# A change to a kernel

A Trainium2 kernel in raw Bass. Each change is traced through the code before it is run; then its result is given, and at the end why.

## The inputs

From the reference program:

~~~python
D_MODEL = 1024
BATCH = 1
SEQ = 1024
DEPTH = 1
DEC_BATCH = 8
DEC_SEQ = 8
PAST_LEN = 8192
PAGE_SIZE = 128
HEAD_DIM = 64
N_HEADS_A = D_MODEL // 128
WIDTH_A = N_HEADS_A * HEAD_DIM
WIDTH_B = D_MODEL - WIDTH_A
MIX_WIDTH = WIDTH_A + WIDTH_B
DILATED_BRANCHES = ((128, 1), (512, 4), (2048, 16))
WIN_MAX = 2048
CONV_WIDTH = 31
D_FF = 2816
N_MEM = 256
N_HEADS_X = 4
HEAD_DIM_X = D_MODEL // N_HEADS_X
EPS = 1e-6
kernel_name = 'hybrid_dilated_conformer_decoder_step'
_drawn_inputs = setup_inputs
def setup_inputs(seed: int = 0) -> dict:
    key = jax.random.key(seed)
    ks = iter(jax.random.split(key, 48))
    nrm = lambda shape, scale: jax.random.normal(next(ks), shape, jnp.float32) * scale
    gain = lambda shape: 1.0 + nrm(shape, 0.02)
    w_buf = min(WIN_MAX, PAST_LEN)
    L = DEPTH
    return {
        'x_prompt': nrm((BATCH, SEQ, D_MODEL), 1.0),
        'x_sample': nrm((DEC_BATCH, DEC_SEQ, D_MODEL), 1.0),
        'mem_prompt': nrm((BATCH, N_MEM, D_MODEL), 1.0),
        'cache_win_k': nrm((L, DEC_BATCH, w_buf, N_HEADS_A, HEAD_DIM), 1.0),
        'cache_win_v': nrm((L, DEC_BATCH, w_buf, N_HEADS_A, HEAD_DIM), 1.0),
        'cache_conv': nrm((L, DEC_BATCH, CONV_WIDTH - 1, WIDTH_B), 0.5),
        'cache_mem_k': nrm((L, DEC_BATCH, N_MEM, N_HEADS_X, HEAD_DIM_X), 1.0),
        'cache_mem_v': nrm((L, DEC_BATCH, N_MEM, N_HEADS_X, HEAD_DIM_X), 1.0),
        'ffn1_norm': gain((L, D_MODEL)),
        'ffn1_gate': nrm((L, D_MODEL, D_FF), D_MODEL ** -0.5),
        'ffn1_up': nrm((L, D_MODEL, D_FF), D_MODEL ** -0.5),
        'ffn1_down': nrm((L, D_FF, D_MODEL), D_FF ** -0.5),
        'mix_norm': gain((L, D_MODEL)),
        'w_in': nrm((L, D_MODEL, 3 * WIDTH_A + 2 * WIDTH_B), D_MODEL ** -0.5),
        'conv_w': nrm((L, CONV_WIDTH, WIDTH_B), CONV_WIDTH ** -0.5),
        'conv_b': nrm((L, WIDTH_B), 0.02),
        'conv_ln_g': gain((L, WIDTH_B)),
        'conv_ln_b': nrm((L, WIDTH_B), 0.02),
        'w_out': nrm((L, MIX_WIDTH, D_MODEL), MIX_WIDTH ** -0.5),
        'xattn_norm': gain((L, D_MODEL)),
        'mem_norm': gain((L, D_MODEL)),
        'w_cq': nrm((L, D_MODEL, N_HEADS_X * HEAD_DIM_X), D_MODEL ** -0.5),
        'w_ck': nrm((L, D_MODEL, N_HEADS_X * HEAD_DIM_X), D_MODEL ** -0.5),
        'w_cv': nrm((L, D_MODEL, N_HEADS_X * HEAD_DIM_X), D_MODEL ** -0.5),
        'w_co': nrm((L, N_HEADS_X * HEAD_DIM_X, D_MODEL), (N_HEADS_X * HEAD_DIM_X) ** -0.5),
        'ffn2_norm': gain((L, D_MODEL)),
        'ffn2_gate': nrm((L, D_MODEL, D_FF), D_MODEL ** -0.5),
        'ffn2_up': nrm((L, D_MODEL, D_FF), D_MODEL ** -0.5),
        'ffn2_down': nrm((L, D_FF, D_MODEL), D_FF ** -0.5),
        'final_norm': gain((D_MODEL,)),
    }
def setup_inputs(seed=0):
    import zlib
    import numpy as np
    out = dict(_drawn_inputs(seed))
    spreads = {}
    factors = {'ffn1_norm': 6.81,
     'mix_norm': 2.694,
     'conv_b': 3.682,
     'conv_ln_g': 50.52,
     'conv_ln_b': 59.304,
     'xattn_norm': 23.089,
     'mem_norm': 8.644,
     'ffn2_norm': 26.368,
     'final_norm': 25.104,
     'cache_win_k': 2.756,
     'cache_win_v': 3.339}
    for name, (base, spread) in spreads.items():
        noise = np.random.default_rng([zlib.crc32(name.encode()), seed]).standard_normal(out[name].shape)
        drawn = base * np.exp(spread * noise) if base else spread * noise
        out[name] = __import__('jax').numpy.asarray(drawn.astype(out[name].dtype))
    for name, factor in factors.items():
        out[name] = (out[name] * factor).astype(out[name].dtype)
    return out
~~~

## The kernel

This version passes the check below. Parts that the changes do not touch are left out, as marked.

~~~python
from collections import defaultdict
from contextlib import ExitStack
import concourse.bass as bass
import numpy as np
from concourse import mybir
F32 = mybir.dt.float32
F32R = mybir.dt.float32r
ALU = mybir.AluOpType
ACT = mybir.ActivationFunctionType
AX = mybir.AxisListType
P = 128
D = 1024
KT = D // P
SEQ, NB, TS = 1024, 8, 8
TSAMP = NB * TS
T = SEQ + TSAMP
CHUNKS = [(0, 384), (384, 384), (768, T - 768)]
NC = len(CHUNKS)
DFF = 2816
FG = DFF // (2 * P)
H, HD = 8, 64
WA = H * HD
CT = WA // P
CONVW = 31
# ... lines 25 to 33 left out
QT = SEQ // P
MT = NMEM // P
SLOTS = 4
# ... lines 37 to 42 left out
DIL = 4
# ... lines 44 to 46 left out
FAR = P // DIL
BW = FAR * (QT - 2) + 2 * P
# ... lines 49 to 77 left out
def decoder_layer(nc, I, O):
    ctx = ExitStack()
    def sem(name):
        return ctx.enter_context(nc.semaphore(name))
    def alloc(stack, name, shape, dt=F32):
        return stack.enter_context(nc.sbuf_tensor(name, shape, dt))
    z = nc.dram_tensor("z_scratch", (20 * P, T), F32).ap()
    zx = nc.dram_tensor("zx_scratch", (KT * P, T), F32).ap()
    mix = nc.dram_tensor("mix_scratch", (KT * P, T), F32).ap()
# ... lines 87 to 92 left out
    ident = alloc(ctx, "ident", [P, P])
    ones = alloc(ctx, "ones", [P, P])
    vecs = alloc(ctx, "vecs", [P, 61])
# ... lines 96 to 98 left out
    V_CB, V_LG, V_LB = 48, 52, 56
# ... lines 100 to 105 left out
    with ExitStack() as g:
# ... lines 107 to 149 left out
        with ExitStack() as f:
            Us = alloc(f, "Us", [P, CT, NB, PAD + TS])
            U = alloc(f, "U", [P, CT, T])
            ya = alloc(f, "ya", [P, CT, T])
            with ExitStack() as q:
                cc_in = alloc(q, "cc_in", [4 * PAD, 2, WA])
            stage3 = alloc(f, "stage3", [P, 2, T])
            with ExitStack() as q:
# ... lines 158 to 160 left out
            with ExitStack() as q:
                tapped = alloc(q, "tapped", [P, 2, CONVW, TSAMP])
            sq_ln = alloc(f, "sq_ln", [P, CT, T - 768])
# ... lines 164 to 166 left out
    with ExitStack() as g:
        ucs = alloc(g, "ucs", [4 * PAD, 3, WA])
    ahead = ExitStack()
    sbias = alloc(ahead, "sbias", [P, NKEY])
    Qall = alloc(ahead, "Qall", [P, CT, TSAMP])
    Kall = alloc(ahead, "Kall", [P, CT, TSAMP])
# ... lines 173 to 195 stand in the diff
        Kc = alloc(g, "Kc", [P, 6, 512])
        Kt = alloc(g, "Kt", [P, CT, SQ * TS])
        Ss = alloc(g, "Ss", [P, NKEY])
        halves = alloc(g, "halves", [P, H * TS])
        sstat = alloc(g, "sstat", [P, 8])
        mix0 = alloc(g, "mix0", [P, MIX0])
        Vw = alloc(g, "Vw", [P, 2, OB + RB, WA])
        oS = alloc(g, "oS", [P, CT, NB, TS])
        PTs = alloc(g, "PTs", [P, HB + 1, P])
        OV = alloc(g, "OV", [P, WA])
    ahead.close()
    with ExitStack() as g:
        xq.append(alloc(g, "xq1", [P, 2, SEQ]))
        xo = alloc(g, "xo", [P, 2, 2, SEQ])
# ... lines 210 to 215 left out
        cq = alloc(g, "cq", [P, KT, TSAMP])
        below = alloc(g, "below", [P, GAP + 2 * KT * T - 6 * SEQ - 4 * KT * NMEM - 6 * NMEM - 20 - KT * (4 * HX * TS + TSAMP)])
# ... lines 218 to 230 left out
    ps = ctx.enter_context(nc.psum_tensor("ps", [P, 8, 512], F32))
# ... lines 232 to 235 left out
    unit_done = sem("unit_done")
    met = sem("met")
    phase_end = sem("phase_end")
    OUT = O
# ... lines 240 to 243 left out
    UNIT = {}
# ... lines 245 to 248 left out
    COL = UNIT
# ... lines 250 to 268 left out
    S = {n: Sems(n) for n in ("st", "mk", "conv", "pa", "sa", "xa", "xs")}
# ... lines 270 to 284 left out
    shared, base = {}, defaultdict(int)
# ... lines 286 to 290 left out
        S[n] = Sems("g", shared, base)
# ... lines 292 to 305 left out
    win_s = {n: OUT[f"new_win_{n}_sample"].rearrange("o b t h e -> (o b t) (h e)") for n in "kv"}
# ... lines 307 to 310 left out
    WN, WP = len(wsteps), len(wsteps) // 2
# ... lines 312 to 388 left out
    def arrive(eng):
        eng.drain().then_inc(phase_end, 1)
    def barrier(eng, n):
        eng.drain().then_inc(phase_end, 1)
        eng.wait_ge(phase_end, 3 * n)
    @block.sync
    def _(sp):
        def load_unit(parity, split_needed, src, dst=None):
            sp.wait_ge(w_split, split_needed)
            sp.dma_start(raw[:, parity] if dst is None else dst, src).then_inc(raw_full[parity], 16)
        def ffn_loads(name, s):
# ... lines 400 to 417 left out
            def rest(i):
# ... lines 419 to 422 left out
                for w in range(2):
                    for q, need in ((2, 5), (3, 6), (0, 0), (1, 7)):
                        if need:
                            sp.wait_ge(s["lo"], i * NS + (lo + NP + 7 * w + need))
                        else:
                            sp.wait_ge(s["mix"], i * 8 + (mix_ + 4 * w + 4))
# ... lines 429 to 475 left out
        for name, c0, n in rows:
# ... lines 477 to 485 left out
        sp.dma_start(cc_in[:], cache_conv).then_inc(S["conv"]["cc_in"], 16)
        sp.wait_ge(N1["lo"], N1.base["lo"] + NP + NS * REST)
        in_loads()
        A, NM = S["pa"], S["nm"]
        def load_pair(i, p):
            for dst, r0 in ((qT, 0), (kTp, CT), (vT, 2 * CT)):
                sp.dma_start(dst[:, p], z[(2 * i + r0 + p) * P:(2 * i + r0 + p + 1) * P, 0:SEQ]
                             ).then_inc(A[f"in{p}"], 16)
# ... lines 494 to 508 stand in the diff
            for p in range(2):
                sp.wait_ge(A["s_full"], i * WN + WP * (p + 1))
                load_pair(i, p)
                sp.wait_ge(A["s_free"], i * (2 * WN) + 2 * WP * (p + 1))
                load_bias(i, p)
        first_loads("w_out")
        B = S["sa"]
        sp.wait_ge(S["conv"]["ucst"], 32)
        sp.dma_start(sbias[:], I["sample_bias"]).then_inc(B["bias"], 16)
        for dst, r0 in ((Qall, 0), (Kall, CT)):
            sp.dma_start(dst[:], z[r0 * P:(r0 + CT) * P, SEQ:T].rearrange("(k p) t -> p k t", p=P)
                         ).then_inc(B["qk_in"], 16)
        def load_rows(dst, n, b, done):
            c = win_c[n][bass.ds(b, 1), :, :].rearrange("b w e -> (b w) e")
            old = c[0:OLD, :].rearrange("(n g s r) e -> n g s (r e)", g=32, s=8, r=2)
            for n_ in range(OB // 2):
                sp.dma_start(dst[:, 2 * n_:2 * n_ + 2, :], old[n_, :, 0:4]).then_inc(done, 16)
            sp.dma_start(dst[:, OB:OB + RB, :], c[OLD:WBUF, :].rearrange("(p r) e -> p r e", r=RB)).then_inc(done, 16)
        def load_keys(b, slot):
            load_rows(Kw[slot], "k", b, B[f"k{slot}"])
        def load_values(b, slot, row):
            sp.wait_ge(B["v_used"], b + 1)
            load_rows(Vw[:, slot], "v", b, B[f"v{slot}"])
            sp.dma_start(Vn[:, slot], win_s["v"][bass.ds(row, TS), :]).then_inc(B[f"v{slot}"], 16)
        load_keys(0, 0)
        sp.wait_ge(phase_end, 3 * 5)
        sp.wait_ge(A["kst"], 32 * (H // 2) + 32)
        for p in range(2):
            sp.wait_ge(A[f"ost{p}"], 16 * (H // 4) + 16)
# ... lines 538 to 551 left out
        sp.wait_ge(B["o_free"], 1 + 2 * NB)
# ... lines 553 to 572 left out
        sp.wait_ge(phase_end, 3 * 8)
# ... lines 574 to 586 left out
        sp.dma_start(cq[:], zx[:, SEQ:T].rearrange("(k p) t -> p k t", p=P)).then_inc(Y["q_in"], 16)
# ... lines 588 to 623 left out
        for t in range(QT + 1):
            n = P if t < QT else TSAMP
            sp.wait_ge(F["tok"], F.base["tok"] + 2 * (t + 1))
            dst = yp[t * P:t * P + n, :] if t < QT else OUT["y_sample"].rearrange("b t d -> (b t) d")
            sp.dma_start(dst, ytok[0:n, t, :]).then_inc(F["out0"], 16)
        sp.wait_ge(F["out0"], F.base["out0"] + 16 * (QT + 1))
    @block.gpsimd
    def _(pool):
        pool.memset(ident[:], 0.0).then_inc(setup_done, 1)
# ... lines 633 to 646 left out
        def ffn_split(name, s):
# ... lines 648 to 652 left out
            for n in range(NP):
                q = n % 4 if n < 8 else (0, 2, 1, 3)[n - 8]
                pool.wait_ge(s[f"in{q}"], s.base[f"in{q}"] + 16 * (n // 4 + 1))
                if n < RING:
                    pool.wait_ge(unit_done, UNIT[name] + n // 2 + 1)
# ... lines 658 to 660 left out
            def rest(i):
# ... lines 662 to 675 left out
                def add(w, j, out, a, b, op):
                    pool.tensor_tensor(out, a, b, op).then_inc(s["mix"], 1)
                    pool.wait_ge(s["mix"], i * 8 + (mix_ + 4 * w + j + 1))
# ... lines 679 to 696 left out
                for n, q in enumerate((0, 2, 1, 3)):
# ... lines 698 to 701 left out
        def col_split(name, n, first=0, hi_here=True):
            u0, c0 = UNIT[name] + first, COL[name] + first
            with pool.Fori(0, n // 4) as i:
                for j in range(4):
# ... lines 706 to 711 left out
                    split(j % 2, i * 32 + 16 * ((u0 + j) // 2 + 1), i * 4 + (u0 + j), unit_hi(j), unit_lo(j),
                          unit_done, i * 4 + (c0 + j + 1), hi_here)
        def sort_classes():
            A = S["pa"]
            for i in range(H // 4):
                for p in range(2):
# ... lines 718 to 730 stand in the diff
        for name, n in plan:
            if name == "w_out":
                sort_classes()
# ... lines 734 to 738 left out
    def _(pe):
        pe.sem_inc(unit_done, SLOTS)
# ... lines 741 to 748 left out
        def norm(s, chunks, sqt):
            for c, (c0, n) in enumerate(chunks):
                for k in range(KT):
                    pe.wait_ge(s["sq"], s.base["sq"] + c * KT + k + 1)
                    pe.matmul(ps[:, 5 + c, 0:n], ones[:], sqt[:, k % 4, 0:n], start=(k == 0),
                              stop=(k == KT - 1)).then_inc(s["summed"], 1)
# ... lines 755 to 861 left out
        def proj(name, s, nunits, chunks, ah, al, h_need, beside_last=None):
            u0 = UNIT[name]
            nc_ = len(chunks)
            def four(i, beside=None):
                for w in range(4):
                    pe.wait_ge(w_split, i * 4 + (u0 + w + 3))
                    for c, (c0, n) in enumerate(chunks):
# ... lines 869 to 876 left out
                        mm.then_inc(s["part"] if c < nc_ - 1 else unit_done, 1)
# ... lines 878 to 886 left out
        def out_proj(name, s, sn):
            u0 = UNIT[name]
            def row_sum(c):
# ... lines 890 to 893 left out
                pe.matmul(ps[:, 5 + c, 0:n], ones[:], sq[:, j % 4, 0:n], start=False, stop=True
                          ).then_inc(sn["summed"], 1)
            for w in range(KT):
                pe.wait_ge(w_split, u0 + w + 3)
                for c, (c0, n) in enumerate(CHUNKS):
# ... lines 899 to 908 left out
                    mm.then_inc(s["part"] if c < NC - 1 else unit_done, 1)
            for c in range(1, NC):
                row_sum(c)
        def query_proj(s):
            u0 = UNIT["w_cq"]
            with pe.Fori(0, KT // 4) as i:
                for c, (c0, n) in enumerate(CHUNKS):
                    for w in range(4):
# ... lines 917 to 924 left out
                        mm.then_inc(s["part"] if c < NC - 1 else unit_done, 1)
        L, Z, C, M = S["load"], S["st"], S["conv"], S["mk"]
# ... lines 927 to 944 left out
        def spread(t):
            n, c = tile_rows(MT + t), t // 3
            pe.wait_ge(Z["diag"], t + 1)
            if t == 0:
                pe.wait_ge(L["vecs"], L.base["vecs"] + 2)
# ... lines 950 to 953 left out
        def kv_unit(u):
# ... lines 955 to 962 left out
            mm.then_inc(unit_done, 1)
        def kv_tokens(j):
# ... lines 965 to 967 left out
            for g_ in range(4):
# ... lines 969 to 974 left out
                mm.then_inc(M["tok_t"], 1)
# ... lines 976 to 1026 left out
        def ln_sums():
            N = S["ln"]
            for c, (c0, w) in enumerate(CHUNKS):
# ... lines 1030 to 1032 left out
                mm.then_inc(N["summed"], 1)
# ... lines 1034 to 1038 left out
        proj("w_in", S["nm"], 20, CHUNKS, hh, hl, lambda c, k: KT * c + k + 1, beside_projection)
        arrive(pe)
        pe.wait_ge(S["ln"]["var"], S["ln"].base["var"] + NC)
        for k in range(CT):
            pe.wait_ge(C["ug"], k + 1)
            pe.transpose(ps[0:PAD, 4 + k, 0:P], U[:, k, SEQ:SEQ + PAD], ident[:])
            for a in range(2):
                mm = pe.transpose(ps[0:120, 4 + k, (a + 1) * P:(a + 2) * P], cct[:, k, a, :], ident[:])
            mm.then_inc(C["ut"], 1)
# ... lines 1048 to 1059 stand in the diff
            def tbank():
                b = 4 + tf[0] % 2
                pe.wait_ge(A["t_free"], i * WT + (tf[0] + 1))
                tf[0] += 1
                return b
            def tokens(src, p, half):
                b = tbank()
                for k in range(4):
                    mm = pe.transpose(ps[:, b, k * P:(k + 1) * P], src[:, p, (4 * half + k) * P:(4 * half + k + 1) * P],
                                      ident[:])
                mm.then_inc(A["t_full"], 1)
            def scores(n):
                p, t = wsteps[n]
                if n % WP == 0:
                    pe.wait_ge(A[f"in{p}"], i * 64 + 64)
                    pe.wait_ge(A["sorted"], i * 6 + (3 * p + 1))
                if t == 2:
                    pe.wait_ge(A["sorted"], i * 6 + (3 * p + 2))
# ... lines 1078 to 1090 stand in the diff
            def turn(n, h):
                p, t = wsteps[n]
                pe.wait_ge(A["e"], i * (2 * WN) + (2 * n + h + 1))
                b = tbank()
                for k, (c, w) in reversed(list(enumerate(sum(blocks(t), [])))):
                    mm = pe.transpose(ps[0:w, b, k * P:(k + 1) * P], Sb[:, n % 2, h, c:c + w], ident[:])
                mm.then_inc(A["t_full"], 1)
# ... lines 1098 to 1105 stand in the diff
                for k in range(len(whole)):
                    for h in range(2):
                        mm = pe.matmul(ps[:, 6 + n % 2, 64 * h:64 * h + 64], PT[:, n % 2, h, len(cuts) + k, :],
                                       vtok[:, p, t + 1 - len(whole) + k, 64 * h:64 * h + 64], start=(k == 0 and h == 0),
                                       stop=(k == len(whole) - 1 and not cuts), skip_group_check=True)
                for k, (c, w) in enumerate(cuts):
                    for h in range(2):
                        for r in range(DIL):
                            mm = pe.matmul(ps[FAR * r:FAR * (r + 1), 6 + n % 2, 64 * h:64 * h + 64],
                                           PT[0:w, n % 2, h, k, FAR * r:FAR * (r + 1)],
# ... lines 1116 to 1121 stand in the diff
                pe.transpose(ps[:, 6 + n % 2, P:2 * P], O2[:, n % 2].rearrange("p h e -> p (h e)"), ident[:]
                             ).then_inc(A["o_full"], 1)
            scores(0)
            for half in range(2):
                tokens(vT, 0, half)
# ... lines 1127 to 1132 stand in the diff
                        if kind == "f":
                            pe.wait_ge(A["sorted"], i * 6 + (3 * p_ + 3))
                        tokens({"f": vc, "v": vT, "k": kTp}[kind], p_, half)
# ... lines 1136 to 1148 left out
        for i in range(NB // SQ):
# ... lines 1150 to 1162 left out
            def scores(q, k):
                if q % 2 == 0 and k == 0:
                    pe.wait_ge(B["q"], i * (2 * H + 1) + H * (q // 2 + 1) + 1)
# ... lines 1166 to 1204 left out
            def turn_output(q):
                pe.wait_ge(B["ov"], i * SQ + (q + 1))
                pe.wait_ge(B["o_free"], i * (2 * SQ) + (2 * q + 1))
# ... lines 1208 to 1238 left out
        for i in range(HX // 2):
# ... lines 1240 to 1254 left out
            def xvalues(n):
                p, t = xsteps[n]
                pe.wait_ge(X["t_free"], i * XN + (n + 3))
                pe.wait_ge(X["o_free"], i * XN + (n + 1))
# ... lines 1259 to 1356 left out
    def _(act):
        def norm(s, chunks, src, sqt, rst, tbt, hit, split=True):
            for what, c, m in norm_order(len(chunks)):
                c0, n = chunks[c]
                if what == "sq":
                    j = c * KT + m
                    if j >= 4:
                        act.wait_ge(s["summed"], s.base["summed"] + j - 3)
# ... lines 1365 to 1372 left out
        def ffn(s):
            pg, pp, ad, sg, prod, hhi = (s.base[n] for n in ("gate", "pp", "part", "sg", "prod", "hhi"))
            pp += 28
            def turned(q):
                act.wait_ge(s["summed"], s.base["summed"] + q + 1)
# ... lines 1378 to 1385 left out
            def silu(j):
# ... lines 1387 to 1389 left out
                act.activation(gated[:, f, c0:c0 + n], ps[:, j % 4, 0:n], ACT.Silu).then_inc(s["sg"], 1)
# ... lines 1391 to 1411 left out
            def halved(i):
                def keep(w, m, dst, bank):
                    for c in range(2):
                        act.wait_ge(s["pp"], i * 28 + (pp + 14 * w + 2 * m + c + 1))
                        act.copy(part(dst, *((0, 0), (1, 1), (1, 0))[m], c), ps[:, bank + c, 0:CW]).then_inc(s["up"], 1)
                def silu_sum(n, f, t):
                    for c in range(2):
                        act.wait_ge(s["part"], i * 12 + (ad + 2 * n + c + 1))
                        act.activation(part(gated, f, t, c), part(gated, f, t, c), ACT.Silu).then_inc(s["sg"], 1)
# ... lines 1421 to 1430 left out
                for c in range(2):
                    act.wait_ge(s["pp"], i * 28 + (pp + 12 + c + 1))
                    act.activation(part(gated, 0, 1, c), ps[:, c, 0:CW], ACT.Silu).then_inc(s["sg"], 1)
# ... lines 1434 to 1442 left out
        def store_proj(name, s, stg, nunits, first, dst):
            with act.Fori(0, nunits // 4) as i:
                for w in range(4):
                    act.wait_ge(s[f"st{w % 2}"], s.base[f"st{w % 2}"] + i * 32 + 16 * (w // 2 + 1))
                    for c, (c0, n) in enumerate(CHUNKS):
# ... lines 1448 to 1450 left out
                        else:
                            act.wait_ge(unit_done, i * 4 + (SLOTS + COL[name] + first + w + 1))
                        act.copy(stg[:, w % 2, c0:c0 + n], ps[:, j % 4, 0:n]).then_inc(s["free"], 1)
                    act.wait_ge(s["free"], s.base["free"] + i * 12 + (4 + NC * (first + w + 1)))
                    act.dma_start(dst[bass.ds(i * (4 * P) + w * P, P), :], stg[:, w % 2, :]
                                  ).then_inc(s[f"st{w % 2}"], 16)
            for w in range(2):
                act.wait_ge(s[f"st{w}"], s.base[f"st{w}"] + 8 * nunits + 16)
        def gate_units(s):
            C = S["conv"]
            with act.Fori(0, CT // 2) as i:
                for w in range(4):
                    k = bass.ds(i * 2 + w // 2, 1)
                    for c, (c0, n) in enumerate(CHUNKS):
# ... lines 1465 to 1467 left out
                        else:
                            act.wait_ge(unit_done, i * 4 + (SLOTS + COL["w_in"] + w + 1))
# ... lines 1470 to 1479 left out
        def tap_samples(k):
            C = S["conv"]
# ... lines 1482 to 1484 left out
            for t in range(CONVW):
                out = tapped[:, k % 2, t, :].rearrange("p (b t) -> p b t", t=TS)
                if t == 0:
                    act.activation(out, Us[:, k, :, t:t + TS], ACT.Identity, scale=taps[:, k, t:t + 1],
                                   bias=vecs[:, V_CB + k:V_CB + k + 1]).then_inc(C["tapped"], 1)
# ... lines 1490 to 1492 left out
        def ln_squares():
            C, N = S["conv"], S["ln"]
            for c, (c0, n) in enumerate(CHUNKS):
                for k in range(CT):
                    act.wait_ge(C["xc"], c * CT + k + 1)
                    act.activation(square_home(c)[:, k, 0:n], ya[:, k, c0:c0 + n], ACT.Square).then_inc(N["sq"], 1)
        def ln_roots():
            C, N = S["conv"], S["ln"]
# ... lines 1501 to 1516 stand in the diff
                act.wait_ge(s[f"st{w % 2}"], s.base[f"st{w % 2}"] + 16 * (u // 2 + 1))
                for c, (c0, n) in enumerate(CHUNKS):
                    if c < NC - 1:
                        act.wait_ge(s["part"], s.base["part"] + 2 * (2 * CT + u) + c + 1)
# ... lines 1521 to 1526 stand in the diff
                    tap_samples(k)
                if u == 3 * CT - 3:
                    ln_squares()
                if u == 3 * CT - 2:
                    ln_roots()
        def split_input(s):
            for c, (c0, n) in enumerate(CHUNKS):
                kn = KT // len(MIX[c])
                for k in range(KT):
                    if k % kn == 0:
                        act.wait_ge(s[MIX[c][k // kn]], s.base[MIX[c][k // kn]] + 16)
                    if s is S["sc"] and c == NC - 1 and k == 0:
# ... lines 1539 to 1541 left out
        def out_norm(s, sn, beside_last=None):
            def square(j):
# ... lines 1544 to 1548 left out
                dst = sums[:, c, 0:n] if w == 0 else sq[:, j % 4, 0:n]
                act.activation(dst, x[:, w, c0:c0 + n], ACT.Square).then_inc(sn["sq"], 1)
# ... lines 1551 to 1553 left out
            for what, c, k in tail_order():
# ... lines 1555 to 1557 left out
                elif what == "root":
                    act.wait_ge(sn["summed"], sn.base["summed"] + c + 1)
# ... lines 1560 to 1567 left out
        def copy_queries(i, c):
            s, (c0, n) = S["nx"], CHUNKS[c]
            for w in range(4):
# ... lines 1571 to 1574 left out
                else:
                    act.wait_ge(unit_done, i * 4 + SLOTS + COL["w_cq"] + w + 1)
# ... lines 1577 to 1586 left out
        for w in range(2):
            act.sem_inc(S["nm"][f"st{w}"], 16)
# ... lines 1589 to 1605 left out
        def kv_out(u):
            act.wait_ge(unit_done, SLOTS + u + 1)
# ... lines 1608 to 1611 left out
        def kv_tokens(j):
            if j == 1:
                act.wait_ge(M["kvst"], 16)
            for g_ in range(4):
                t, h = divmod(g_, 2)
                act.wait_ge(M["tok_t"], 4 * j + g_ + 1)
# ... lines 1618 to 1658 left out
        norm(S["nm"], CHUNKS, x, sq3, rs3, tb3, hh)
        gate_units(S["nm"])
        store_units(S["nm"])
        arrive(act)
        C = S["conv"]
# ... lines 1664 to 1667 left out
                     ).then_inc(C["ucs"], 1)
        act.wait_ge(C["ucs"], 2 * CT)
        act.dma_start(new_conv_p, ucs[0:PAD, 0, :]).then_inc(C["ucst"], 16)
# ... lines 1671 to 1682 stand in the diff
            tf = [0]
            def evac(dst):
                act.wait_ge(A["t_full"], i * WT + (tf[0] + 1))
                nb = dst.shape[1]
                act.copy(dst, ps[:, 4 + tf[0] % 2, 0:nb * P].rearrange("p (k c) -> p k c", c=P)
                         ).then_inc(A["t_free"], 1)
                tf[0] += 1
            def tokens(kind, p, half):
                if kind == "v" and half == 0:
                    act.wait_ge(A["kst"], i * 64 + (32 + 32 * p))
                dst = {"f": vfar[:, p], "v": vtok[:, p], "k": ktok}[kind]
                evac(dst[:, 4 * half:4 * half + 4, :])
                if half == 1 and kind != "f":
                    act.wait_ge(A["t_free"], i * WT + (tf[0] + 2))
                    act.dma_start(win_p[kind][:, :, bass.ds(i * (2 * P) + p * P, P)], dst[:]).then_inc(A["kst"], 16)
            def exp(n, h):
                p, t = wsteps[n]
                act.wait_ge(A["s_free"], i * (2 * WN) + (2 * WN + 2 * n + h + 1))
                w = far(t) + near(t)
                act.activation(Sb[:, n % 2, h, 0:w], Sb[:, n % 2, h, 0:w], ACT.Exp, bias=stat[:, n % 4, 0, h:h + 1],
                               scale=-1.0, accum_out=stat[:, n % 4, 1, h:h + 1]).then_inc(A["e"], 1)
# ... lines 1704 to 1716 stand in the diff
                        continue
                    if n >= 2 and h == 0 and c == 0:
                        act.wait_ge(A["v_full"], i * WN + (n - 1))
# ... lines 1720 to 1722 left out
                if n == WP + 2:
                    store(0)
            store(1)
        act.wait_ge(A["tokst"], 32)
# ... lines 1727 to 1770 left out
        for i in range(HX // 2):
# ... lines 1772 to 1775 left out
            def xstore(p):
                act.wait_ge(X["o_free"], i * XN + (2 + QT * (p + 1)))
# ... lines 1778 to 1838 left out
    def _(dve):
        def norm(s, chunks, src, sqt, rst, tbt, gain, hit, lot, split=True):
# ... lines 1841 to 1846 left out
            for what, c, m in norm_order(len(chunks)):
                c0, n = chunks[c]
                if what == "var":
                    dve.wait_ge(s["summed"], s.base["summed"] + KT * (c + 1))
# ... lines 1851 to 1868 left out
        def ffn(s, sn, beside_last=None):
# ... lines 1870 to 1884 left out
            def differences(k):
# ... lines 1886 to 1890 left out
                for c in range(2):
# ... lines 1892 to 1896 left out
                    dve.tensor_tensor(a[c], a[c], l12(c), ALU.subtract).then_inc(s["summed"], 1)
                for c in range(2):
# ... lines 1899 to 1903 left out
                    dve.tensor_tensor(b[c], b[c], l11(c), ALU.add).then_inc(s["summed"], 1)
                    low(6 * k + c, tl[:, 0, k, c * CW:(c + 1) * CW], a[c], th[:, 0, k, c * CW:(c + 1) * CW])
                for c in range(2):
# ... lines 1907 to 1910 left out
                    dve.tensor_tensor(a[c], a[c], l21(c), ALU.add).then_inc(s["summed"], 1)
# ... lines 1912 to 1914 left out
            def last_difference(n):
# ... lines 1916 to 1925 left out
                dve.tensor_tensor(out, out, l11, ALU.subtract).then_inc(s["summed"], 1)
# ... lines 1927 to 1978 left out
            def halved(i, beside=None):
                def summed(w, n, out, bank, kept):
# ... lines 1981 to 2026 left out
        def add_proj(name, s, sn, gain):
            split_input(s)
            arrive(dve)
            def add(j):
# ... lines 2031 to 2034 left out
                else:
                    dve.wait_ge(unit_done, SLOTS + COL[name] + w + 1)
# ... lines 2037 to 2081 left out
        dve.sem_inc(S["pa"]["o_free"], 2)
        for p in range(2):
            dve.sem_inc(S["pa"][f"ost{p}"], 16)
        L, Z, C, N1 = S["load"], S["st"], S["conv"], S["n1"]
# ... lines 2086 to 2134 left out
        for t in range(QT + 1):
# ... lines 2136 to 2140 left out
            if t == 5:
                dve.wait_ge(L["vecs_t"], L.base["vecs_t"] + 1)
                dve.tensor_copy(vecs[:, 0:60], ps[:, 7, 0:60]).then_inc(L["vecs"], 1)
                dve.tensor_copy(taps[:], ps[:, 7, 64:64 + CT * CONVW].rearrange("p (k t) -> p k t", t=CONVW)
                                ).then_inc(L["vecs"], 1)
        inverse(MT + QT)
        dve.wait_ge(L["vecs"], L.base["vecs"] + 2)
# ... lines 2148 to 2167 left out
        for what, k, t in conv_order():
            if what == "sum":
                sum_samples(k)
            elif what == "glu":
                dve.wait_ge(S["nm"]["free"], S["nm"].base["free"] + 4 + 2 * NC * (k + 1))
# ... lines 2173 to 2177 left out
            else:
                bank = 4 + 2 * (k % 2)
                acc = ps[:, bank:bank + 2, :].rearrange("p b c -> p (b c)")
                src, dst, w = U[:, k, t:t + SEQ], acc if t < CONVW - 1 else ya[:, k, 0:SEQ], taps[:, k, t:t + 1]
# ... lines 2182 to 2190 left out
        for c, (c0, n) in enumerate(CHUNKS):
# ... lines 2192 to 2194 left out
            dve.tensor_scalar(mu[:, c % 2, 0:n], ps[:, LNB[c], 0:n], 1.0 / WA, None, ALU.mult).then_inc(C["mu"], 1)
            dve.wait_ge(C["mu"], c + 1)
            for k in range(CT):
                dve.tensor_tensor(ya[:, k, c0:c0 + n], ya[:, k, c0:c0 + n], mu[:, c % 2, 0:n], ALU.subtract
# ... lines 2199 to 2203 left out
        for c, (c0, n) in enumerate(CHUNKS):
            dve.wait_ge(N["summed"], N.base["summed"] + c + 1)
            dve.tensor_scalar(mrs[:, c, 0:n], ps[:, LNB[c], 0:n], 1.0 / WA, EPS, ALU.mult, ALU.add
                              ).then_inc(N["var"], 1)
        for c, (c0, n) in enumerate(CHUNKS):
# ... lines 2209 to 2211 left out
            for k in range(CT):
                dve.scalar_tensor_tensor(out=ya[:, k, c0:c0 + n], in0=ya[:, k, c0:c0 + n],
                                         scalar=vecs[:, V_LG + k:V_LG + k + 1], in1=mrs[:, c, 0:n], op0=ALU.mult,
                                         op1=ALU.mult).then_inc(C["ln"], 1)
        arrive(dve)
        arrive(dve)
        dve.wait_ge(C["ut"], CT)
        A = S["pa"]
# ... lines 2220 to 2228 stand in the diff
                w = far(t) + near(t)
                if n % WP == 0 and h == 0:
                    dve.wait_ge(A[f"in{p}"], i * 64 + 64)
# ... lines 2232 to 2234 left out
                dve.tensor_tensor_reduce(out=Sb[:, n % 2, h, 0:w], in0=ps[:, 2 * h + n % 2, 0:w],
                                         in1=pb[:, p, h, BW - w:BW],
                                         scale=-0.125, scalar=3.0e38, op0=ALU.add, op1=ALU.min,
                                         accum_out=stat[:, n % 4, 0, h:h + 1]).then_inc(A["s_free"], 1)
            def normalise(n):
                dve.wait_ge(A["e"], i * (2 * WN) + (2 * n + 2))
                dve.reciprocal(stat[:, n % 4, 2, :], stat[:, n % 4, 1, :]).then_inc(A["r"], 1)
                dve.wait_ge(A["r"], i * WN + (n + 1))
                dve.wait_ge(A["v_full"], i * WN + (n + 1))
                dve.tensor_tensor(O2[:, n % 2], ps[:, 6 + n % 2, 0:P].rearrange("p (h e) -> p h e", e=HD),
                                  stat[:, n % 4, 2, :].unsqueeze(2).to_broadcast([P, 2, HD]), ALU.mult
                                  ).then_inc(A["scaled"], 1)
            def output(n):
# ... lines 2248 to 2253 stand in the diff
            for h in range(2):
                mask(0, h)
            for n in range(WN):
# ... lines 2257 to 2262 stand in the diff
                    normalise(n - 1)
            output(WN - 2)
            normalise(WN - 1)
            output(WN - 1)
        arrive(dve)
        B = S["sa"]
        dve.sem_inc(B["t_freed"], 1)
        dve.sem_inc(B["o_free"], 1)
        dve.sem_inc(B["s_free"], 2)
        dve.tensor_tensor(halves[:], ident[:, 0:64], ident[:, 64:P], ALU.add).then_inc(B["qz"], 1)
        dve.wait_ge(B["bias"], 16)
        dve.wait_ge(B["qk_in"], 32)
        for i in range(NB // SQ):
            def queries(q):
                dve.wait_ge(B["s_full"], i * SQ + (q + 2))
                for h in range(H):
# ... lines 2279 to 2290 left out
            def swap(dst, src, need):
                for half in range(2):
                    dve.tensor_copy(sstat[64 * half:64 * half + 64, dst:dst + 1],
                                    sstat[64 - 64 * half:128 - 64 * half, src:src + 1]).then_inc(B["mx"], 1)
# ... lines 2295 to 2313 left out
            def output(q):
                dve.wait_ge(B["ot"], i * SQ + (q + 1))
                for hf in range(2):
                    rows_ = slice(64 * hf, 64 * hf + 64)
                    src = ps[rows_, 7, 0:CT * 80].rearrange("p (k c) -> p k c", c=80)[:, :, hf * TS:(hf + 1) * TS]
                    dve.tensor_copy(oS[rows_, :, bass.ds(i * SQ + q, 1), :].rearrange("p k o t -> p k (o t)"), src
                                    ).then_inc(B["o_free"], 1)
# ... lines 2321 to 2349 left out
        dve.sem_inc(X["o_free"], 2)
        for p in range(2):
            dve.sem_inc(X[f"ost{p}"], 16)
        for i in range(HX // 2):
# ... lines 2354 to 2365 left out
            def xout(n):
# ... lines 2367 to 2370 left out
                dve.tensor_copy(xo[:, p, :, t * P:(t + 1) * P], ps[:, 4 + n % 2, 0:2 * P]
                                .rearrange("p (k c) -> p k c", c=P)).then_inc(X["o_free"], 1)
# ... lines 2373 to 2400 left out
        for i in range(2):
# ... lines 2402 to 2423 left out
            for h in range(HX):
                src = ps[:, 6 + h // 2, (h % 2) * 2 * P:(h % 2 + 1) * 2 * P].rearrange("p (k b c) -> p k b c", k=2, b=4)
                dst = mixin[:, NC - 1, 2 * h:2 * h + 2, SEQ - 768 + 32 * i:SEQ - 768 + 32 * i + 32]
# ... lines 2427 to 2482 left out
~~~

## The check

Each version is built for the chip and then run in the instruction-level simulator with its race detector on. The run must end, and the outputs must be finite and agree with the reference within bounds. A version can fail by a data race, a semaphore race, a deadlock, NaN or inf, wrong values, a read of memory that it has not written, or a refusal by the build. The simulator fills memory that was never written with NaN and refuses most reads of bytes that still belong to an earlier tile.

## Change 1, to the kernel above

~~~diff
--- before.py
+++ after.py
@@ -173,23 +173,27 @@
     Kw = [alloc(ahead, "Kw0", [P, OB + RB, WA])]
     Qc = alloc(ahead, "Qc", [P, 2, CT, H * TS])
     with ExitStack() as g:
-        qT = alloc(g, "qT", [P, 2, SEQ])
-        kTp = alloc(g, "kTp", [P, 2, SEQ])
-        vT = alloc(g, "vT", [P, 2, SEQ])
-        pb = alloc(g, "pb", [P, 2, 2, BW])
-        ks = alloc(g, "ks", [P, 2, CT, TSAMP])
-        kvs = alloc(g, "kvs", [TSAMP, 2, WA])
-        qs = alloc(g, "qs", [P, 2, SEQ])
         Sb = alloc(g, "Sb", [P, 2, 2, BW])
         kc = alloc(g, "kc", [P, 2, SEQ])
         vc = alloc(g, "vc", [P, 2, SEQ])
         PT = alloc(g, "PT", [P, 2, 2, 4, P])
+        ktok = alloc(g, "ktok", [P, QT, P])
+        O2 = alloc(g, "O2", [P, 2, 2, HD])
+        stat = alloc(g, "stat", [P, 4, 3, 2])
+        alloc(g, "below_qs", [P, 480])
+        qs = alloc(g, "qs", [P, 2, SEQ])
+        alloc(g, "below_qkvb", [P, 192])
+        qkvb = alloc(g, "qkvb", [P, 2, CT, T])
+        qT, kTp, vT = (qkvb[:, :, j, 0:SEQ] for j in range(3))
+        pb = qkvb[:, :, 3, 0:2 * BW].rearrange("p a (h n) -> p a h n", h=2)
+        with ExitStack() as q:
+            alloc(q, "before_ks", [P, SEQ])
+            ks = alloc(q, "ks", [P, CT, 2, TSAMP])
+            kvs = alloc(q, "kvs", [P, WA])
+        oT = alloc(g, "oT", [P, 2, SEQ])
+        alloc(g, "stage3_end", [P, 128])
         vtok = alloc(g, "vtok", [P, 2, QT, P])
         vfar = alloc(g, "vfar", [P, 2, QT, P])
-        ktok = alloc(g, "ktok", [P, QT, P])
-        oT = alloc(g, "oT", [P, 2, SEQ])
-        stat = alloc(g, "stat", [P, 4, 3, 2])
-        O2 = alloc(g, "O2", [P, 2, 2, HD])
     with ExitStack() as g:
         Kw.append(alloc(g, "Kw1", [P, OB + RB, WA]))
         Vn = alloc(g, "Vn", [TS, 2, WA])
@@ -494,15 +498,16 @@
         def load_bias(i, p):
             sp.dma_start(pb[:, p], I["prompt_bias"][4 * i + 2 * p:4 * i + 2 * p + 2, :, :].rearrange("h p n -> p h n")
                          ).then_inc(A[f"in{p}"], 16)
-        sp.wait_ge(unit_done, SLOTS + COL["w_out"])
+        sp.wait_ge(S["ln"]["summed"], S["ln"].base["summed"] + NC)
         load_bias(0, 0)
         sp.wait_ge(NM["st0"], NM.base["st0"] + 16 + 16 * (CT + 1))
         load_pair(0, 0)
         for w in range(2):
             sp.wait_ge(NM[f"st{w}"], NM.base[f"st{w}"] + 16 + 8 * 3 * CT)
         for a in range(2):
-            sp.dma_start(ks[:, a], z[(1 + a) * CT * P:(2 + a) * CT * P, SEQ:T].rearrange("(k p) t -> p k t", p=P)
+            sp.dma_start(ks[:, :, a, :], z[(1 + a) * CT * P:(2 + a) * CT * P, SEQ:T].rearrange("(k p) t -> p k t", p=P)
                          ).then_inc(A["tok_in"], 16)
+        sp.wait_ge(S["conv"]["obst"], 16 * NC)
         load_pair(0, 1)
         load_bias(0, 1)
         for i in range(1, H // 4):
@@ -718,13 +723,11 @@
                     pool.wait_ge(A[f"in{p}"], i * 64 + 64)
                     pool.wait_ge(S["conv"]["ug"], CT)
                     pool.sem_inc(met, 1)
-                    pool.tensor_copy(qs[:, p].rearrange("c (t r j) -> c t r j", r=DIL, j=FAR),
+                    pool.tensor_copy(qs[:, 1 - p].rearrange("c (t r j) -> c t r j", r=DIL, j=FAR),
                                      qT[:, p].rearrange("c (t j r) -> c t r j", r=DIL, j=FAR)).then_inc(A["sorted"], 1)
                     for src, dst in ((kTp, kc), (vT, vc)):
                         if p == 0 and dst is kc:
-                            pool.wait_ge(phase_end, 3 * 4)
-                        if p == 0 and dst is vc:
-                            pool.wait_ge(S["conv"]["obst"], 16 * NC)
+                            pool.wait_ge(unit_done, SLOTS + COL["w_out"])
                             pool.sem_inc(met, 1)
                         pool.tensor_copy(dst[:, p].rearrange("c (r s) -> c r s", r=DIL),
                                          src[:, p].rearrange("c (s r) -> c r s", r=DIL)).then_inc(A["sorted"], 1)
@@ -1048,12 +1051,7 @@
         arrive(pe)
         A = S["pa"]
         pe.wait_ge(S["nm"]["free"], S["nm"].base["free"] + 4 + 20 * NC)
-        pe.wait_ge(A["tok_in"], 32)
         pe.wait_ge(C["ucs"], 2 * CT)
-        for a in range(2):
-            for k in range(CT):
-                mm = pe.transpose(ps[0:TSAMP, 6 + a, k * P:(k + 1) * P], ks[:, a, k, :], ident[:])
-            mm.then_inc(A["tok_t"], 1)
         for i in range(H // 4):
             tf = [0]
             upto = {}
@@ -1078,13 +1076,13 @@
                 pe.wait_ge(A["s_free"], i * (2 * WN) + (2 * WN + 2 * n - 2))
                 for h in range(2):
                     mm = pe.matmul(ps[:, 2 * h + n % 2, far(t):far(t) + near(t)],
-                                   qs[64 * h:64 * h + 64, p, t * P:(t + 1) * P],
+                                   qs[64 * h:64 * h + 64, 1 - p, t * P:(t + 1) * P],
                                    kTp[64 * h:64 * h + 64, p, (t + 1) * P - near(t):(t + 1) * P], start=True, stop=True)
                 if far(t):
                     for r in range(DIL):
                         for h in range(2):
                             mm = pe.matmul(ps[FAR * r:FAR * (r + 1), 2 * h + n % 2, 0:far(t)],
-                                           qs[64 * h:64 * h + 64, p, t * P + FAR * r:t * P + FAR * (r + 1)],
+                                           qs[64 * h:64 * h + 64, 1 - p, t * P + FAR * r:t * P + FAR * (r + 1)],
                                            kc[64 * h:64 * h + 64, p, r * (SEQ // DIL):r * (SEQ // DIL) + far(t)],
                                            start=True, stop=True)
                 mm.then_inc(A["s_full"], 1)
@@ -1098,8 +1096,8 @@
                 upto[n] = tf[0]
             def values(n):
                 p, t = wsteps[n]
-                if i == 0 and n == 0:
-                    pe.wait_ge(A["tok_e"], 2)
+                if i == 0 and n == 3:
+                    pe.wait_ge(A["tok_e"], 1)
                 pe.wait_ge(A["t_free"], i * WT + (upto[n] + 2))
                 pe.wait_ge(A["o_free"], i * WN + (n + 1))
                 cuts, whole = blocks(t)
@@ -1116,6 +1114,12 @@
                                            vfar[0:w, p, 2 * r + k, 64 * h:64 * h + 64], start=False,
                                            stop=(k == len(cuts) - 1), skip_group_check=True)
                 mm.then_inc(A["v_full"], 1)
+            def sample_tokens():
+                pe.wait_ge(A["tok_in"], 32)
+                pe.wait_ge(A["o_free"], 4)
+                for k in range(CT):
+                    mm = pe.transpose(ps[:, 7, k * P:(k + 1) * P], ks[:, k].rearrange("p a t -> p (a t)"), ident[:])
+                mm.then_inc(A["tok_t"], 1)
             def turn_output(n):
                 pe.wait_ge(A["scaled"], i * WN + (n + 1))
                 pe.sem_inc(met, 1)
@@ -1127,6 +1131,8 @@
             for n in range(WN):
                 if n + 1 < WN:
                     scores(n + 1)
+                if i == 0 and n == 4:
+                    sample_tokens()
                 for kind, p_, half in turns(n):
                     if kind != "p":
                         pe.wait_ge(A[f"in{p_}"], i * 64 + 64)
@@ -1501,16 +1507,16 @@
             for c, (c0, w) in enumerate(CHUNKS):
                 act.wait_ge(N["var"], N.base["var"] + c + 1)
                 act.activation(mrs[:, c, 0:w], mrs[:, c, 0:w], ACT.Sqrt).then_inc(N["std"], 1)
-        def ln_end():
+        def ln_end(c):
             C = S["conv"]
-            for c, (c0, n) in enumerate(CHUNKS):
-                for k in range(CT):
-                    act.wait_ge(C["ln"], CT * c + k + 1)
-                    act.activation(ya[:, k, c0:c0 + n], ya[:, k, c0:c0 + n], ACT.Silu,
-                                   bias=vecs[:, V_LB + k:V_LB + k + 1]).then_inc(C["ob"], 1)
-                act.wait_ge(C["ob"], CT * (c + 1))
-                act.dma_start(mix[CT * P:KT * P, c0:c0 + n].rearrange("(k p) t -> p k t", p=P), ya[:, :, c0:c0 + n]
-                              ).then_inc(C["obst"], 16)
+            c0, n = CHUNKS[c]
+            for k in range(CT):
+                act.wait_ge(C["ln"], CT * c + k + 1)
+                act.activation(ya[:, k, c0:c0 + n], ya[:, k, c0:c0 + n], ACT.Silu,
+                               bias=vecs[:, V_LB + k:V_LB + k + 1]).then_inc(C["ob"], 1)
+            act.wait_ge(C["ob"], CT * (c + 1))
+            act.dma_start(mix[CT * P:KT * P, c0:c0 + n].rearrange("(k p) t -> p k t", p=P), ya[:, :, c0:c0 + n]
+                          ).then_inc(C["obst"], 16)
         def store_units(s):
             for u in range(3 * CT):
                 w = u % 4
@@ -1521,6 +1527,8 @@
                     else:
                         act.wait_ge(unit_done, SLOTS + COL["w_in"] + 2 * CT + u + 1)
                     act.copy(stage3[:, w % 2, c0:c0 + n], ps[:, (w * NC + c) % 4, 0:n]).then_inc(s["free"], 1)
+                    if u == 3 * CT - 1 and c < NC - 1:
+                        ln_end(c)
                 act.wait_ge(s["free"], s.base["free"] + 4 + NC * (2 * CT + u + 1))
                 act.dma_start(z[u * P:(u + 1) * P, :], stage3[:, w % 2, :]).then_inc(s[f"st{w % 2}"], 16)
                 for k in {0: [0], 1: [1], 4: [2], 5: [3]}.get(u, []):
@@ -1671,12 +1679,7 @@
         act.dma_start(new_conv_s, ucs[:, 1:3, :]).then_inc(C["ucst"], 16)
         A = S["pa"]
         act.sem_inc(A["t_free"], 2)
-        ln_end()
-        act.wait_ge(A["tok_e"], 2)
-        act.dma_start(win_s["k"], kvs[:, 0, :]).then_inc(A["tokst"], 16)
-        act.dma_start(win_s["v"], kvs[:, 1, :]).then_inc(A["tokst"], 16)
-        for w in range(2):
-            act.wait_ge(S["nm"][f"st{w}"], S["nm"].base[f"st{w}"] + 8 * 3 * CT + 16)
+        ln_end(NC - 1)
         arrive(act)
         act.sem_inc(A["kst"], 32)
         for i in range(H // 4):
@@ -1704,13 +1707,19 @@
             def store(p):
                 act.wait_ge(A["o_free"], i * WN + (2 + WP * (p + 1)))
                 act.dma_start(mix[bass.ds(i * (2 * P) + p * P, P), 0:SEQ], oT[:, p]).then_inc(A[f"ost{p}"], 16)
+            for half in range(2):
+                tokens("v", 0, half)
             exp(0, 0)
             exp(0, 1)
-            act.wait_ge(C["obst"], 16 * NC)
-            for half in range(2):
-                tokens("v", 0, half)
+            if i == 0:
+                for w in range(2):
+                    act.wait_ge(S["nm"][f"st{w}"], S["nm"].base[f"st{w}"] + 8 * 3 * CT + 16)
             for n in range(WN):
                 p, t = wsteps[n]
+                if i == 0 and n == 6:
+                    act.wait_ge(A["tok_e"], 1)
+                    act.dma_start(win_s["k"], kvs[0:TSAMP, :]).then_inc(A["tokst"], 16)
+                    act.dma_start(win_s["v"], kvs[TSAMP:2 * TSAMP, :]).then_inc(A["tokst"], 16)
                 for kind, h, c in turns(n):
                     if kind != "p":
                         tokens(kind, h, c)
@@ -2220,9 +2229,6 @@
         dve.wait_ge(unit_done, SLOTS + COL["w_out"])
         dve.memset(Qc[:], 0.0).then_inc(S["sa"]["qz"], 1)
         dve.wait_ge(S["sa"]["qz"], 1)
-        for a in range(2):
-            dve.wait_ge(A["tok_t"], a + 1)
-            dve.tensor_copy(kvs[:, a, :], ps[0:TSAMP, 6 + a, :]).then_inc(A["tok_e"], 1)
         for i in range(H // 4):
             def mask(n, h):
                 p, t = wsteps[n]
@@ -2248,6 +2254,8 @@
                 p, t = wsteps[n]
                 if n % WP == 0:
                     dve.wait_ge(A[f"ost{p}"], i * 16 + 16)
+                if i == 0 and n == WP:
+                    dve.wait_ge(A["tokst"], 32)
                 dve.wait_ge(A["o_full"], i * WN + (n + 1))
                 dve.tensor_copy(oT[:, p, t * P:(t + 1) * P].rearrange("c (j r) -> c r j", r=DIL),
                                 ps[:, 6 + n % 2, P:2 * P].rearrange("c (r j) -> c r j", r=DIL)).then_inc(A["o_free"], 1)
@@ -2257,6 +2265,9 @@
                 if n + 1 < WN:
                     for h in range(2):
                         mask(n + 1, h)
+                if i == 0 and n == 4:
+                    dve.wait_ge(A["tok_t"], 1)
+                    dve.tensor_copy(kvs[:], ps[:, 7, :]).then_inc(A["tok_e"], 1)
                 if n >= 2:
                     output(n - 2)
                 if n >= 1:
~~~

### Trace

1. Hunks in order.
- Allocation: attention buffers reordered. `qT`, `kTp`, `vT` and `pb` become slices of `qkvb`; `ks` and `kvs` sit in a closed stack under `oT`; pads `below_qs`, `below_qkvb`, `before_ks`, `stage3_end`.
- SP: first wait becomes `S["ln"]["summed"]`; `ks` takes a new shape; an `obst` wait precedes `load_pair(0, 1)`.
- Pool: `qs[:, 1 - p]`; before `kc`, `unit_done` replaces `phase_end`; the `obst` wait goes.
- PE: sample transposes move from the start (banks 6, 7) to `sample_tokens()` at n = 4 (bank 7); scores use `qs[:, 1 - p]`; the `tok_e` wait moves to `values(3)`.
- ACT: `ln_end(c)` split, chunks 0 and 1 inside unit 11; v tokens before the first exps; st waits and win_s stores move.
- DVE: `kvs` copy at n = 4 from bank 7; a `tokst` wait before `output(WP)`.

2. Offsets above `ahead`, in floats: BW = 32·6 + 256 = 448, so Sb 1792; kc, vc, PT 2048 each → 7936; ktok → 8960; O2 → 9216; stat → 9240; pad → 9720; qs → 11768; pad → 11960; qkvb 8704 → 20664. Us is 4·8·38 = 1216, so if qkvb starts at U, Us starts at 10744 and qs[:,1] (10744–11768) lies inside Us, with qs[:,0] just under it. Then qkvb[:,0] is U and qkvb[:,1] is ya (4·1088 each). Next, 1024 + 512 + 512 + 128 = 2176 is exactly stage3 (2·1088). The base of the earlier stack is in left-out lines, but every length fits. The group's total goes from 26904 to 26936 floats, 128 bytes more: small growth.

3. Does `load_bias(0, 0)` overwrite live U? It writes U[:,3] columns 0–895. Conv reads of U end in the ya writes that feed the centred squares; `summed` at base + NC means PE has summed all three chunks. Squares parked by `square_home(c)`, wherever they are, have been read too. The later PE transpose reads `U[:, k, SEQ:SEQ + PAD]`, columns 1024–1053; qT, kTp and vT stop at 1024 and pb at 896. Disjoint.

4. `load_pair(0, 0)` needs z rows 0, 4 and 8, all even units stored on st0. Those are its 1st, 3rd and 5th stores, and the wait is base + 16 + 80 = five stores, serialised by the `st` waits of `store_units`. Data is present. `load_pair(0, 1)` and `load_bias(0, 1)` write ya; `obst` 48 is all three mix stores, the last readers.

5. `ks`: both st waits ask 16 + 96, six stores each, so stage3 has been read before `ks` lands on it. `ks[:, :, a, :]` is [P, 4, 64], matching "p k t".

6. Pool: the p = 0 `qs[:,1]` write lies in Us. It follows in0 = 64, hence `summed`, hence the sample taps of chunk 2. `kc` and `vc` follow `unit_done` for all of w_in, so PE is finished with that phase's operands. `met` still gets its one increment. Scores read the same `1 - p` slot, and the sorted counts are unchanged. For i = 1 each slot still belongs to one p.

7. Can `ln_end(0)` inside unit 11 hang? It waits `C["ln"]` from DVE, which needs `std`. `ln_roots()` ran at u = 10, and already needed `var` for all chunks. DVE's multiplications then need nothing more from ACT. `ln_end(1)` likewise. PE may stall on a bank for a moment, but nothing in that chain waits for the stall. `ln_end(2)` follows the ucs work and precedes everything that needs `obst`; PE's `ucs` wait does not depend on it.

8. ACT order: the v tokens now precede exp(0,0). PE issues scores(0), then the two token transposes, needing only t_free (2 given by `act.sem_inc`) and in0. No exp is required there. vtok lies beyond stage3, over earlier tapped/sq_ln space; ACT has already waited for all 12 `ln` counts, and PE's sums precede its transposes in order. The kst count for i = 1 is 64 + 32 = 96, equal to 32 plus the four stores of i = 0.

9. oT[:,0] covers `before_ks`, part of stage3. `output(0)` follows values(0), which needs the PT copies; ACT makes those after the moved st waits. Ordered, though DVE itself waits for no st.

10. `sample_tokens()` at n = 4: `o_free` ≥ 4 is the initial 2 plus output(0) and output(1), so bank 7's odd-step contents have been consumed. Is values(3) behind it? The PE call lines are left out. DVE at n runs `output(n - 2)` and `normalise(n - 1)`, finishing step WN-1 after its loop, and ACT at n waits `v_full` n-1; both fit PE running values(n-1) in trip n. Then values(3) comes in trip 4, after the transposes, and output(1), at DVE trip 3, needs turn_output(1) from PE trip 3. Were values(n) called in trip n, values(3) would wait in trip 3 for a copy not yet fed: a hang. The printed lags favour the first reading.

11. Trip 4 by hand: PE scores(5); transposes; tok_t = 1. DVE mask(5), copy, tok_e = 1, output(2) from bank 6, normalise(3) on v_full 4. PE runs values(3) after tok_e. DVE's read of bank 7 therefore meets no PE write. The PSUM page of the Trainium skill says two engines in one bank and quadrant collide even at different columns; this wait covers all columns. No accumulation group is open in bank 7 when the transposes clear its bits.

12. Values: the transpose of `ks[:, k]` as "p (a t)" gives partitions a·64 + t and columns k·128 + p. `kvs[0:64]` is k and `kvs[64:128]` is v, each 64 × 512 in win_s order.

13. `kvs` reuse: ACT at n = 6 waits tok_e, then stores. oT[:,1] lies over ks and kvs; its first write is output(8) at DVE trip 10, after `tokst` 32 covers both stores. The `ks` reads precede tok_t. ACT's trip 6 does not depend on DVE trip 10.

14. Legality: the slices of `qkvb` step along the free dimension, and "p a (h n)" splits a contiguous 896. Transposes are 128 × 128 into one bank, and the DVE copy is a plain PSUM to SBUF fp32 copy.

15. Weighing: no fault found. The riskiest new access is the bank 7 transposes, closed by `pe.wait_ge(A["o_free"], 4)` before and the `tok_e` wait in values(3) after. What remains open is the hidden place of values(n-1) and the hidden base of the earlier stack; a hang or a race would come from those. The forecast is a pass.

Verdict before the run: it passes the check (chance of passing: 80 in 100).

### Result

The version failed with a data race.

~~~text
RaceCondition: Single-core race (core 0)
WRITE(Kc) without proper synchronization with prior op READ(ktok) that updates pa_kst to 160, but this WRITE only waited on pa_kst >= 128. The prior op is SDMA packets on HWDGE queue of Activation (qActDynamicHW) engines 0,1,2,3,4,5,6,7,8,9,10,11,12,13,14,15 (#31 on engine 0).
Prior Instruction I-12003 : ACT DMACopy wait:S[pa_t_free]>=76 out=[dt.float32@out_new_win_k_prompt_set+384:[[512, 128], [65536, 8], [1, 128]]] in=[dt.float32@ktok_set:[[1024, 128], [128, 8], [1, 128]]] queue=qActDynamicHW mode=Copy oob_is_err=True cce_op=AluOpType.bypass single_packet=False ant_dge_precooked=True  update:S[pa_kst]+=16
Current Instruction I-14799 : DVE TensorCopy wait:S[sa_t_full]>=4 out=[dt.float32@Kc_set+1536:[[3072, 128], [1, 512]]] in=[dt.float32@ps_set+512:[[4096, 128], [1, 512]]]  update:S[sa_t_freed]++1
~~~

## Trying a fix

The DVE copy into `Kc` has no order after the ACT store reading `ktok`. That store raises `pa_kst` to 160; the copy's order reaches only 128, the wait of `tokens("v", 1, 0)` at i = 1. The initial 32 plus eight stores of 16 make 160. Over the same base, `Kw1` (likely 5120 floats) and `Vn` (1024) put `Kc` at 6144. The change moved `ktok` to 7936-8960, so slot 3 of `Kc`, 7680-8192, overlaps it. SP waits for 160, but `load_keys(0, 0)` is issued before that wait, so the first key transposes need nothing behind it. A repair can give the compute engines the final count. `oT` moved as well, to 20664-22712, and only SP waits for `ost` 48. Waits keep the new layout.

~~~diff
--- before.py
+++ after.py
@@ -1733,4 +1733,7 @@
                     store(0)
             store(1)
+        act.wait_ge(A["kst"], 32 * (H // 2) + 32)
+        for p in range(2):
+            act.wait_ge(A[f"ost{p}"], 16 * (H // 4) + 16)
         act.wait_ge(A["tokst"], 32)
         act.wait_ge(C["ucst"], 32)
@@ -2278,4 +2281,7 @@
         arrive(dve)
         B = S["sa"]
+        dve.wait_ge(A["kst"], 32 * (H // 2) + 32)
+        for p in range(2):
+            dve.wait_ge(A[f"ost{p}"], 16 * (H // 4) + 16)
         dve.sem_inc(B["t_freed"], 1)
         dve.sem_inc(B["o_free"], 1)
~~~

ACT and DVE both hold the final `kst` and `ost` counts before they write any sample buffer, so `Kc` and whatever lies over `oT` follow the stores. The counts, 160 and 48, equal SP's own. Every store is issued before ACT's new waits and needs only DVE work before `arrive(dve)`, so no cycle forms. No space changes. The remaining risk is another overlap of the new layout in left-out lines. Chance of passing: 80 in 100.

The patched version passed the check.

The pass confirms that the named race is gone; the patched version was not run on a chip. DVE's `kst` wait covers the named pair. The `ost` waits and both ACT waits add order beyond that pair, and what lies over `oT` rests on left-out lines. "before they write any sample buffer" is false: `dve.memset(Qc[:], 0.0)` runs earlier, on bytes below the reused ones. Given up: the `halves` add no longer overlaps the last stores.

## Why change 1 failed

The rule is that a compute engine's write over bytes a DMA still reads must be ordered after that DMA's completion, and the DMA page of the Trainium skill says that only the full increment shows the transfer has ended. A wait made by SP orders DVE only through something SP issues afterwards, and the DMAs behind DVE's `bias` and `qk_in` waits, like the first key load, are issued before it.

In the kernel before change 1 placement protected `ktok`: it began at float 23552 of its stack, far above `Kc`.

A chip could store wrong keys, though the store is issued much earlier (not run).

The trace in hindsight. Step 2 went wrong. It computed "ktok → 8960" and compared the new layout only with the stack before it, then closed on "every length fits" and 128 bytes of growth. The stack after it, where `Kw1`, `Vn` and `Kc` reuse the same addresses, was never visited.

Step 8 counted `kst` correctly from i = 0 to i = 1 (96), but did not take the final value and ask who waits for it. In the printed code that is SP; DVE has no printed `kst` wait, and ACT's `arrive` drains the engine, which is no DMA completion. The patched version gives both engines that wait.

Step 15 named the hidden earlier base and the place of `values(n-1)` as the open risks; the failure came from neither.

To carry over. When a change moves a buffer within a stack whose addresses a later stack reuses, check each DMA that may still read it against every write of the later stack to the same bytes. A compute engine's write there must be ordered after the DMA's completion, for example by that engine's own wait for the full count or through another engine that has waited.
